# A change to a kernel

A Trainium2 kernel in Tile for eight cores. Each change is traced through the code before it is run; then its result is given, and at the end why.

## The inputs

From the reference program:

~~~python
D_MODEL = 2048
BATCH = 1
SEQ = 512
DEPTH = 1
N_BRANCH = 4
BRANCH_WIDTH = D_MODEL // 4
LRU_WIDTH = BRANCH_WIDTH
LRU_BLOCKS = 8
LRU_BLOCK_DIM = LRU_WIDTH // LRU_BLOCKS
LRU_CONV = 4
LRU_C = 8.0
POOL_WIDTH = BRANCH_WIDTH
POOL_WINDOWS = (2, 4, 8, 16)
POOL_GROUPS = 4
POOL_GROUP_DIM = POOL_WIDTH // POOL_GROUPS
SCONV_WIDTH = BRANCH_WIDTH
SCONV_K = 3
ATTN_HEADS = 8
HEAD_DIM = BRANCH_WIDTH // ATTN_HEADS
ATTN_WIDTH = ATTN_HEADS * HEAD_DIM
Q_BLOCK = 128
D_FF = 4 * D_MODEL
EPS = 1e-6
IN_SIZES = (LRU_WIDTH, POOL_WIDTH, 3 * SCONV_WIDTH, 3 * ATTN_WIDTH, ATTN_HEADS, N_BRANCH * D_MODEL)
N_IN = sum(IN_SIZES)
kernel_name = "hybrid_gated_parallel_mixers"
_drawn_inputs = setup_float32
def setup_float32(seed: int = 0) -> dict:
    key = jax.random.key(0)
    ks = jax.random.split(key, 24)
    L, D, W = DEPTH, D_MODEL, BRANCH_WIDTH
    nrm = lambda k, shape, fan: jax.random.normal(k, shape, jnp.float32) * (fan ** -0.5)
    u = jax.random.uniform(ks[9], (L, LRU_WIDTH), jnp.float32, 0.9, 0.999)
    a0 = u ** (1.0 / LRU_C)
    return {
        "x": jax.random.normal(ks[0], (BATCH, SEQ, D), jnp.float32),
        "norm_mix_g": 1.0 + 0.1 * jax.random.normal(ks[1], (L, D), jnp.float32),
        "w_in": nrm(ks[2], (L, D, N_IN), D),
        "lru_conv_w": nrm(ks[3], (L, LRU_CONV, LRU_WIDTH), LRU_CONV),
        "lru_conv_b": 0.02 * jax.random.normal(ks[4], (L, LRU_WIDTH), jnp.float32),
        "lru_wr": nrm(ks[5], (L, LRU_BLOCKS, LRU_BLOCK_DIM, LRU_BLOCK_DIM), LRU_BLOCK_DIM),
        "lru_br": 0.02 * jax.random.normal(ks[6], (L, LRU_WIDTH), jnp.float32),
        "lru_wi": nrm(ks[7], (L, LRU_BLOCKS, LRU_BLOCK_DIM, LRU_BLOCK_DIM), LRU_BLOCK_DIM),
        "lru_bi": 0.02 * jax.random.normal(ks[8], (L, LRU_WIDTH), jnp.float32),
        "lru_lambda": jnp.log(a0) - jnp.log1p(-a0),
        "pool_w": nrm(ks[10], (L, POOL_GROUPS, POOL_GROUP_DIM, POOL_GROUP_DIM), POOL_GROUP_DIM),
        "pool_scale": 1.0 + 0.1 * jax.random.normal(ks[11], (L, POOL_WIDTH), jnp.float32),
        "sconv_w": nrm(ks[12], (L, SCONV_K, SCONV_WIDTH), SCONV_K),
        "q_norm_g": 1.0 + 0.1 * jax.random.normal(ks[13], (L, HEAD_DIM), jnp.float32),
        "k_norm_g": 1.0 + 0.1 * jax.random.normal(ks[14], (L, HEAD_DIM), jnp.float32),
        "forget_b": jax.random.uniform(ks[15], (L, ATTN_HEADS), jnp.float32, 1.0, 5.0),
        "w_branch": nrm(ks[16], (L, N_BRANCH, W, D), W),
        "w_out": nrm(ks[17], (L, D, D), D),
        "norm_mlp_g": 1.0 + 0.1 * jax.random.normal(ks[18], (L, D), jnp.float32),
        "w_mlp_up": nrm(ks[19], (L, D, D_FF), D),
        "w_mlp_down": nrm(ks[20], (L, D_FF, D), D_FF),
    }
def setup_float32(seed=0):
    import zlib
    import numpy as np
    out = dict(_drawn_inputs(seed))
    spreads = {}
    factors = {'lru_br': 45.046, 'lru_bi': 31.647, 'q_norm_g': 4.929, 'k_norm_g': 5.051}
    for name, (base, spread) in spreads.items():
        noise = np.random.default_rng([zlib.crc32(name.encode()), seed]).standard_normal(out[name].shape)
        drawn = base * np.exp(spread * noise) if base else spread * noise
        out[name] = __import__('jax').numpy.asarray(drawn.astype(out[name].dtype))
    for name, factor in factors.items():
        out[name] = (out[name] * factor).astype(out[name].dtype)
    return out
def setup_inputs():
    return {k: jnp.asarray(v).astype(jnp.bfloat16) for k, v in setup_float32(0).items()}
~~~

## The kernel

This version passes the check below.

~~~python
import contextlib
import numpy as np
import ml_dtypes
from concourse import mybir
import concourse.bass as bass
BF = mybir.dt.bfloat16
F32 = mybir.dt.float32
AF = mybir.ActivationFunctionType
OP = mybir.AluOpType
AX = mybir.AxisListType
AXS = ("core_a", "core_b", "hbm")
GROUPS = [list(range(8))]
PAT = "R p f -> S p R f"
EPS = 1e-6
def input_shard_spec():
    return {
        "x": (None, None, AXS),
        "norm_mix_g": (None, AXS),
        "norm_mlp_g": (None, AXS),
        "lru_conv_w": (None, None, AXS),
        "lru_conv_b": (None, AXS),
        "lru_br": (None, AXS),
        "lru_bi": (None, AXS),
        "lru_lambda": (None, AXS),
        "lru_wr": (None, AXS, None, None),
        "lru_wi": (None, AXS, None, None),
        "sconv_w": (None, None, AXS),
        "forget_b": (None, AXS),
        "w_branch": (None, None, None, AXS),
        "w_out": (None, None, AXS),
        "w_mlp_up": (None, None, AXS),
        "w_mlp_down": (None, None, AXS),
    }
def _consts():
    p = np.arange(128)[:, None]
    j = np.arange(128)[None, :]
    ident = (p == j).astype(np.float32)
    one = np.ones((128, 2), np.float32)
    mask = np.where(j > p, -1e30, 0.0).astype(np.float32)
    halves = np.zeros((128, 2), np.float32)
    halves[0:64, 0] = 1.0
    halves[64:128, 1] = 1.0
    cst = np.concatenate([mask, halves, one], 1).astype(ml_dtypes.bfloat16)
    bands = []
    for w in (2, 4, 8, 16):
        inside = (j - p >= 0) & (j - p < w)
        d = inside / w - ident
        d0 = inside / np.minimum(j + 1, w) - ident
        prev = ((j + 128 - p) < w) / w
        bands.append(np.concatenate([d0, prev, 0 * d, 0 * d, d, prev], 1))
    band = np.concatenate(bands, 0).astype(ml_dtypes.bfloat16)
    return ident.astype(ml_dtypes.bfloat16), cst, band
def kernel(tc, ins, outs):
    nc = tc.nc
    V, A, T, S, G = nc.vector, nc.scalar, nc.tensor, nc.sync, nc.gpsimd
    out = outs[0]
    w_in = ins["w_in"]
    id_np, cst_np, band_np = _consts()
    id_d = nc.inline_tensor(id_np, name="id_np")
    cst_d = nc.inline_tensor(cst_np, name="cst_np")
    hot_d = nc.inline_tensor(np.eye(8, dtype=np.float32).astype(ml_dtypes.bfloat16), name="hot_np")
    band_d = nc.inline_tensor(band_np, name="band_np")
    pid = S.partition_id()
    st = contextlib.ExitStack()
    with st:
        st.enter_context(tc.manual_schedule())
        P = st.enter_context(tc.tile_pool(name="P", bufs=1, side="left"))
        PS = st.enter_context(tc.tile_pool(name="PS", bufs=1, space=bass.MemoryType.PSUM))
        e1 = contextlib.ExitStack()
        E1 = e1.enter_context(tc.tile_pool(name="E1", bufs=1, side="right"))
        e2 = contextlib.ExitStack()
        E2 = e2.enter_context(tc.tile_pool(name="E2", bufs=1, side="left"))
        def mm(name):
            return PS.tile([128, 512], F32, name=name, tag="mm", bufs=4)
        def sm(name):
            return PS.tile([128, 512], F32, name=name, tag="sm", bufs=3)
        def ring(name):
            return P.tile([128, 4096], BF, name=name, tag="w8", bufs=6)
        cst = P.tile([128, 132], BF, name="cst")
        idt = P.tile([128, 128], BF, name="idt")
        ident = idt[:, :]
        ones1 = cst[:, 130:131]
        maskt = cst[:, 0:128]
        halves = cst[:, 128:130]
        gmix = P.tile([128, 2], BF, name="gmix")
        gmixf = P.tile([128, 2], F32, name="gmixf")
        prm = P.tile([128, 16], BF, name="prm")
        pf = P.tile([128, 16], F32, name="pf")
        prm2 = P.tile([128, 4], BF, name="prm2")
        pf2 = P.tile([128, 4], F32, name="pf2")
        px = P.tile([128, 8], F32, name="px")
        xTo = P.tile([128, 2, 512], BF, name="xTo")
        st1 = P.tile([128, 4], F32, name="st1")
        st1a = P.tile([128, 8, 4], F32, name="st1a")
        rs1 = P.tile([128, 4], F32, name="rs1")
        st2 = P.tile([128, 4], F32, name="st2")
        st2a = P.tile([128, 8, 4], F32, name="st2a")
        rs2 = P.tile([128, 4], F32, name="rs2")
        brW = P.tile([128, 2, 8, 256], BF, name="brW")
        woW = P.tile([128, 16, 256], BF, name="woW")
        mg = P.tile([128, 2, 512], BF, name="mg")
        x1 = P.tile([128, 2, 512], BF, name="x1")
        x1g = P.tile([128, 2, 512], BF, name="x1g")
        x1a = P.tile([128, 2, 8, 512], BF, name="x1a")
        x1n = P.tile([128, 4, 256], BF, name="x1n")
        xTa = E1.tile([128, 2, 8, 512], BF, name="xTa")
        ya = E1.tile([128, 2, 8, 512], BF, name="ya")
        mga = E1.tile([128, 2, 8, 512], BF, name="mga")
        wgs = E1.tile([128, 4, 192], BF, name="wgs")
        psl = E1.tile([128, 4], BF, name="psl")
        pslf = E1.tile([128, 4], F32, name="pslf")
        fp = E1.tile([128, 32], F32, name="fp")
        fpa = E1.tile([128, 8, 32], F32, name="fpa")
        tg = E1.tile([128, 2, 4, 512], BF, name="tg")
        xn = E2.tile([128, 4, 256], BF, name="xn", tag="xn")
        xg = E2.tile([128, 2, 512], BF, name="xg", tag="xg")
        wz = E2.tile([128, 512], BF, name="wz")
        gWv = lambda t: t[:].rearrange("p (j r c) -> p j r c", j=2, r=8)
        gW = [gWv(ring("gW0"))]
        wA = ring("wA")[:].rearrange("p (i k c) -> p i k c", i=2, k=16)
        wB = ring("wB")[:].rearrange("p (i k c) -> p i k c", i=2, k=16)
        wT = [wB[:, 0], wA[:, 0], wA[:, 1]]
        wBx = wB[:, 1].rearrange("p k c -> p (k c)")
        wbp = wBx[:, 0:1024].rearrange("p (g c) -> p g c", g=4)
        wg = wBx[:, 1024:1536].rearrange("p (g c) -> p g c", g=4)
        gW += [gWv(ring(f"gW{b}")) for b in range(1, 4)]
        wV = E2.tile([128, 16, 128], BF, name="wV")
        band = E2.tile([128, 768], BF, name="band")
        wf = E2.tile([128, 2, 8], BF, name="wf")
        hot = E2.tile([128, 8], BF, name="hot")
        wrp = E2.tile([128, 128], BF, name="wrp")
        V.memset(prm[:], 0.0)
        V.memset(prm2[:], 0.0)
        V.memset(wz[:], 0.0)
        xv = ins["x"][0].rearrange("(t p) d -> p t d", p=128)
        S.dma_start(out=xn[:], in_=xv)
        A.dma_start(out=idt[:], in_=id_d[:, :])
        col = lambda ap: ap.rearrange("o c -> c o")
        A.dma_start(out=gmix[:], in_=ins["norm_mix_g"][0].rearrange("(j p) -> p j", p=128))
        def gcols(b, j):
            src = w_in[0, :, bass.ds(pid * 256 + (4104 + b * 2048), 256)].rearrange("(r j p) c -> p r j c", j=2, p=128)
            return src[:, :, j, :]
        def wcols(c0, n=64):
            return w_in[0, :, bass.ds(pid * 64 + c0, n)].rearrange("(k p) c -> p k c", p=128)
        S.dma_start(out=gW[0][:, 0], in_=gcols(0, 0))
        S.dma_start(out=wf[:], in_=w_in[0, bass.ds(pid * 256, 256), 4096:4104].rearrange("(j p) c -> p j c", p=128))
        c1 = contextlib.ExitStack()
        cc1 = c1.enter_context(tc.collective(
            replica_groups=GROUPS,
            shared_outs=[xTa[:], ya[:], st1a[:], fpa[:], mga[:], x1a[:]], sems=12))
        sem_i = [0]
        def send(cc, dst, src):
            i = sem_i[0]
            sem_i[0] += 1
            n = cc.remote_dma_broadcast_einops(dst, src, remote_sem=cc.sems[i], repeat=PAT)
            cc.wait_inc(cc.sems[i], n, acquire=[dst])
        G.memset(wrp[:], 0.0)
        scr = mm("scr0")
        def dummy(n):
            for _ in range(n):
                T.matmul(scr[:], wz[:, 0:128], wz[:], start=True, stop=True)
        dummy(5)
        V.tensor_copy(gmixf[:], gmix[:])
        tp = []
        for j in range(2):
            t_ = PS.tile([128, 512], BF, name=f"xtp{j}", tag="sm", bufs=3)
            tp.append(t_)
            for t in range(4):
                T.transpose(t_[:, t * 128:(t + 1) * 128], xn[:, t, j * 128:(j + 1) * 128], ident)
            hv = [slice(0, 256), slice(256, 512)]
            if j == 0:
                for h in hv:
                    V.tensor_scalar(xg[:, j, h], t_[:, h], gmixf[:, j:j + 1], None, OP.mult)
                    send(cc1, xTa[:, 0, :, h], xg[:, 0, h])
                V.memset(gW[0][0:1, 1, 0, 0:1], 0.0)
                V.memset(gW[0][0:1, 1, 4, 0:1], 0.0)
                sqj = E2.tile([128, 256], BF, name="sqj")
                for t in range(4):
                    A.activation(sqj[:], xn[:, t, :], AF.Square, accum_out=st1[:, t:t + 1])
                send(cc1, st1a[:], st1[:])
            else:
                for h in hv:
                    A.activation(xg[:, j, h], t_[:, h], AF.Copy, scale=gmixf[:, j:j + 1])
                    send(cc1, xTa[:, 1, :, h], xg[:, 1, h])
                A.copy(wT[1][0:1, 0, 0:1], gmixf[0:1, 0:1])
        dummy(4)
        psfp = sm("psfp")
        for t in range(4):
            for j in range(2):
                T.matmul(psfp[:, t * 8:t * 8 + 8], xg[:, j, t * 128:(t + 1) * 128], wf[:, j, :], start=j == 0, stop=j == 1)
        V.tensor_copy(fp[:], psfp[:, 0:32])
        send(cc1, fpa[:], fp[:])
        for j in range(2):
            V.tensor_copy(xTo[:, j, :], tp[j][:])
        for q in range(2):
            S.dma_start(out=gW[0][:, 1, q * 4:(q + 1) * 4], in_=gcols(0, 1)[:, q * 4:(q + 1) * 4])
        wA5 = wT[1].rearrange("p (r j) c -> p r j c", j=2)
        for j in range(2):
            for ci, c0 in enumerate((0, 1536)):
                src = w_in[0, :, bass.ds(pid * 64 + c0, 64)].rearrange("(r j p) c -> p r j c", j=2, p=128)
                S.dma_start(out=wA5[:, :, j, ci * 64:(ci + 1) * 64], in_=src[:, :, j, :])
        S.dma_start(out=wT[2][:, :, 0:64], in_=wcols(2048))
        S.dma_start(out=wT[2][:, :, 64:128], in_=wcols(1024))
        S.dma_start(out=wV[:, :, 0:64], in_=wcols(3584))
        S.dma_start(out=wV[:, :, 64:128], in_=wcols(512))
        S.dma_start(out=hot[:], in_=hot_d[bass.ds(pid, 1), :].to_broadcast([128, 8]))
        S.dma_start(out=cst[:], in_=cst_d[:, :])
        S.dma_start(out=wrp[0:64, 0:64], in_=ins["lru_wr"][0, 0])
        S.dma_start(out=wrp[0:64, 64:128], in_=ins["lru_wi"][0, 0])
        S.dma_start(out=wT[0][:, :, 0:64], in_=wcols(2560))
        S.dma_start(out=wT[0][:, :, 64:128], in_=wcols(3072))
        S.dma_start(out=band[:], in_=band_d[bass.ds((pid // 2) * 128, 128), :])
        G.dma_start(out=prm[:, 15:16], in_=ins["forget_b"][0:1, 0:1].to_broadcast([128, 1]))
        G.dma_start(out=prm[0:64, 11:12], in_=col(ins["lru_lambda"][0:1, :]))
        G.dma_start(out=prm[0:64, 4:8], in_=ins["lru_conv_w"][0].rearrange("k c -> c k"))
        G.dma_start(out=prm[64:128, 5:8], in_=ins["sconv_w"][0].rearrange("k c -> c k"))
        G.dma_start(out=prm[0:64, 8:9], in_=col(ins["lru_conv_b"][0:1, :]))
        G.dma_start(out=prm[0:64, 9:10], in_=col(ins["lru_br"][0:1, :]))
        G.dma_start(out=prm[64:128, 9:10], in_=col(ins["lru_bi"][0:1, :]))
        for b in range(1, 4):
            for j in range(2):
                S.dma_start(out=gW[b][:, j], in_=gcols(b, j))
        BL, BU = (0, 3), (2, 1)
        for p_ in range(2):
            S.dma_start(out=brW[0:64, p_], in_=ins["w_branch"][0, BL[p_]].rearrange("(r q) c -> q r c", q=64))
            if p_ == 0:
                S.dma_start(out=brW[64:128, p_], in_=ins["w_branch"][0, BU[p_]].rearrange("(r q) c -> q r c", q=64))
            else:
                S.dma_start(out=wg, in_=ins["pool_w"][0].rearrange("g i j -> i g j"))
                S.dma_start(out=wbp, in_=ins["w_branch"][0, 1].rearrange("(g p) c -> p g c", p=128))
        S.dma_start(out=woW[:], in_=ins["w_out"][0].rearrange("(k p) c -> p k c", p=128))
        KT = [(R, j) for j in range(2) for R in range(8)]
        def proj(i, name):
            ps = mm(name)
            for n, (R, j) in enumerate(KT):
                T.matmul(ps[:], wT[i][:, R * 2 + j, :], xTa[:, j, R, :], start=n == 0, stop=n == 15)
            return ps
        g0 = [[mm(f"g0{h}{c}") for c in range(2)] for h in range(2)]
        def gate0(j, h):
            for c, R in [(c, R) for q in range(0, 8, 4) for c in range(2) for R in range(q, q + 4)]:
                    T.matmul(g0[h][c][:, 0:256], gW[0][:, j, R, c * 128:(c + 1) * 128], xTa[:, j, R, h * 256:(h + 1) * 256],
                             start=j == 0 and R == 0, stop=j == 1 and R == 7)
        gate0(0, 0)
        gate0(0, 1)
        V.tensor_reduce(rs1[:], st1a[:].rearrange("p r t -> p t r"), AX.X, OP.add)
        V.tensor_scalar(rs1[:], rs1[:], 1.0 / 2048, EPS, OP.mult, OP.add)
        A.activation(rs1[:], rs1[:], AF.Sqrt)
        V.reciprocal(rs1[:], rs1[:])
        rb = E2.tile([128, 2, 4, 128], BF, name="rb")
        rhi = P.tile([128, 4], BF, name="rhi")
        rlo = P.tile([128, 4], BF, name="rlo")
        def spread(dst, hi, lo, src, n=4):
            V.tensor_copy(hi[:], src)
            V.tensor_tensor(lo[:], src, hi[:], OP.subtract)
            for h, s_ in enumerate((hi, lo)):
                V.tensor_copy(dst[:, h].rearrange("p a (b c) -> p (a b) c", b=n // 4),
                              s_[:].unsqueeze(2).to_broadcast([128, n, 512 // n]))
        def rows(ps, sp, parts=2):
            for t in range(4):
                for h in range(parts):
                    T.matmul(ps[:, t * 128:(t + 1) * 128], sp[:, h, t, :], ident, start=h == 0, stop=h == parts - 1)
        V.tensor_copy(rhi[:], rs1[:])
        V.tensor_copy(rb[:, 0], rhi[:].unsqueeze(2).to_broadcast([128, 4, 128]))
        vpad = E2.tile([128, 4, 128], BF, name="vpad")
        zpad = E2.tile([128, 4, 128], BF, name="zpad")
        kh = E2.tile([128, 512], BF, name="kh")
        CX = E2.tile([128, 516], BF, name="CX")
        pw = P.tile([128, 8], F32, name="pw")
        G.memset(vpad[:], 0.0)
        G.memset(zpad[:], 0.0)
        G.memset(wgs[:], 0.0)
        G.memset(kh[:], 0.0)
        qh = E2.tile([128, 512], BF, name="qh")
        G.memset(qh[64:128, :], 0.0)
        G.memset(qh[64:65, :], 1.0)
        G.memset(qh[96:97, :], 1.0)
        G.memset(CX[:], 0.0)
        V.memset(pw[:], -0.5)
        G.dma_start(out=prm2[0:64, 0:1], in_=col(ins["q_norm_g"][0:1, :]))
        G.dma_start(out=prm2[64:128, 0:1], in_=col(ins["k_norm_g"][0:1, :]))
        G.dma_start(out=prm2[:, 2:4], in_=ins["norm_mlp_g"][0].rearrange("(j p) -> p j", p=128))
        G.dma_start(out=psl[:], in_=ins["pool_scale"][0].rearrange("(g p) -> p g", p=128))
        gate0(1, 0)
        psr = sm("psr")
        rows(psr, rb, 1)
        rsb = E1.tile([128, 512], F32, name="rsb")
        A.copy(rsb[:], psr[:])
        gate0(1, 1)
        z0 = []
        for h in range(2):
            z = E1.tile([128, 512], F32, name=f"z0{h}", tag="zt", bufs=2)
            z0.append(z)
            for c in range(2):
                V.tensor_tensor(z[:, c * 256:(c + 1) * 256], g0[h][c][:, 0:256], rsb[:, h * 256:(h + 1) * 256], OP.mult)
        ps2 = proj(1, "psT2")
        gcx = E2.tile([128, 512], BF, name="gcx")
        xcx = E2.tile([128, 512], BF, name="xcx")
        gbx = E2.tile([128, 512], BF, name="gbx")
        up_ = slice(64, 128)
        lo = slice(0, 64)
        V.tensor_tensor(CX[lo, 3:515], ps2[lo, :], rsb[lo, :], OP.mult)
        V.tensor_tensor(gcx[up_, :], ps2[up_, :], rsb[up_, :], OP.mult)
        V.tensor_copy(pf[:], prm[:])
        V.tensor_scalar(px[:, 0:1], pf[:, 15:16], -1.0, None, OP.mult)
        A.activation(px[:, 1:2], pf[:, 11:12], AF.Softplus, scale=-1.0)
        V.tensor_scalar(px[:, 2:3], pf[:, 9:10], 0.5, None, OP.mult)
        V.tensor_scalar(px[:, 1:2], px[:, 1:2], -4.0, None, OP.mult)
        ps3 = proj(2, "psT3")
        V.tensor_tensor(xcx[up_, :], ps3[lo, :], rsb[lo, :], OP.mult)
        V.tensor_tensor(CX[up_, 3:515], gcx[up_, :], xcx[up_, :], OP.mult)
        V.tensor_tensor(gbx[up_, :], ps3[up_, :], rsb[up_, :], OP.mult)
        psv = mm("psV").rearrange("p (t c) -> p t c", t=4)
        for t in range(4):
            for n, (R, j) in enumerate(KT):
                T.matmul(psv[:, t, :], xTa[:, j, R, t * 128:(t + 1) * 128], wV[:, R * 2 + j, :],
                         start=n == 0, stop=n == 15)
        Pm = [E2.tile([128, (Q + 1) * 128], BF, name=f"Pm{Q}") for Q in range(4)]
        sst = E2.tile([128, 12], F32, name="sst")
        def att_s(Q):
            n = (Q + 1) * 128
            ps = (mm if Q == 3 else sm)(f"psS{Q}")
            d, qs = Q * 128, qh[:, Q * 128:n]
            T.matmul(ps[:, 0:n], qs, kh[:, 0:n], start=True, stop=True)
            V.tensor_tensor(ps[:, d:n], ps[:, d:n], maskt, OP.add)
            V.tensor_reduce(sst[:, Q:Q + 1], ps[:, 0:n], AX.X, OP.max, negate=True)
            A.activation(Pm[Q][:], ps[:, 0:n], AF.Exp, bias=sst[:, Q:Q + 1], accum_out=sst[:, 4 + Q:5 + Q])
        def att_n(Q):
            V.reciprocal(sst[:, 8 + Q:9 + Q], sst[:, 4 + Q:5 + Q])
            V.tensor_scalar(Pm[Q][:], Pm[Q][:], sst[:, 8 + Q:9 + Q], None, OP.mult)
        PTa = E2.tile([128, 4, 512], BF, name="PTa")
        def att_t(Q):
            n = (Q + 1) * 128
            pt = PS.tile([128, 512], BF, name=f"psPT{Q}", tag="sm", bufs=3)
            for K in range(Q + 1):
                T.transpose(pt[:, K * 128:(K + 1) * 128], Pm[Q][:, K * 128:(K + 1) * 128], ident)
            A.copy(PTa[:, 0:Q + 1, Q * 128:n], pt[:, 0:n].rearrange("p (k q) -> p k q", q=128))
        yy = PS.tile([128, 512], F32, name="yy", tag="yy", bufs=1)
        def att_v():
            for K in range(3, -1, -1):
                T.matmul(yy[:, K * 128:512], vpad[:, K, :], PTa[:, K, K * 128:512],
                         start=False, stop=K == 0, skip_group_check=K > 0)
        def fold():
            pt = PS.tile([128, 512], BF, name="pswg", tag="sm", bufs=3)
            for g in range(4):
                T.transpose(pt[:, g * 128:(g + 1) * 128], wg[:, g, :], ident)
            for g in range(4):
                A.activation(wgs[:, g, 64:192], pt[:, g * 128:(g + 1) * 128], AF.Copy, scale=pslf[:, g:g + 1])
        def fold2(g):
            pw_ = sm(f"psf{g}")
            for r in range(2):
                T.matmul(pw_[:, r * 256:(r + 1) * 256], wgs[:, g, r * 64:r * 64 + 128], wbp[:, g, :], start=True, stop=True)
            A.copy(brW[64:128, 1, 2 * g:2 * g + 2, :].rearrange("p r c -> p (r c)"), pw_[64:128, :])
        def pool_b():
            for s in range(4):
                n = (512, 256, 256, 128)[s]
                o = 0 if s == 0 else 512
                T.matmul(yy[:, s * 128:s * 128 + n], zpad[:, s, :], band[:, o:o + n],
                         start=s == 0, stop=False, skip_group_check=s > 0)
        ym = E2.tile([128, 2, 512], BF, name="ym", tag="xg")
        U = E2.tile([128, 512], F32, name="U")
        Ub = E2.tile([128, 512], BF, name="Ub")
        def conv(part):
            if part == 0:
                V.tensor_scalar(U[:], CX[:, 3:515], pf[:, 7:8], pf[:, 8:9], OP.mult, OP.add)
            for k in ((0,), (1, 2))[part]:
                V.scalar_tensor_tensor(U[:], CX[:, k:k + 512], pf[:, 4 + k:5 + k], U[:], OP.mult, OP.add)
            if part == 1:
                V.tensor_copy(Ub[:], U[:])
        L = lambda n: E2.tile([128, 512], F32, name=n)
        tr, aa, th, gi, a2 = L("tr"), L("aa"), L("th"), L("gi"), L("a2")
        def lru_g():
            pr = sm("psr_")
            T.matmul(pr[:], wrp[:], Ub[:], start=True, stop=True)
            A.activation(tr[:], pr[:], AF.Tanh, scale=0.5, bias=px[:, 2:3])
            A.activation(aa[lo, :], tr[lo, :], AF.Exp, scale=px[lo, 1:2], bias=px[lo, 1:2])
            A.activation(th[lo, :], tr[lo, :], AF.Tanh, scale=px[lo, 1:2], bias=px[lo, 1:2])
        def lru_m():
            V.scalar_tensor_tensor(th[lo, :], a2[lo, :], 1.0, th[lo, :], OP.add, OP.mult)
            A.activation(th[lo, :], th[lo, :], AF.Sqrt, scale=-0.25)
        def lru_s():
            V.tensor_tensor(gi[lo, :], gi[lo, :], th[lo, :], OP.mult)
            V.tensor_tensor_scan(ym[lo, 0, :], aa[lo, :], gi[lo, :], 0.0, OP.mult, OP.add)
            V.tensor_tensor(ym[up_, 0, :], U[up_, :], gbx[up_, :], OP.mult)
            send(cc1, ya[:, 0], ym[:, 0, :])
        def y1():
            A.copy(ym[:, 1, :], yy[:])
            send(cc1, ya[:, 1], ym[:, 1, :])
        gps = {}
        def gate(h, b, c, mid=None):
            if c == 0:
                gps[0] = mm(f"psg{h}{b}").rearrange("p (c t) -> p c t", c=2)
            ps = gps[0]
            for n, (R, j) in enumerate(KT):
                T.matmul(ps[:, c, :], gW[b][:, j, R, c * 128:(c + 1) * 128],
                         xTa[:, j, R, h * 256:(h + 1) * 256], start=n == 0, stop=n == 15)
                if n == 8 and mid is not None:
                    mid()
        zt = {}
        def gate_z(h, b):
            z = E1.tile([128, 2, 256], F32, name=f"zt{h}{b}", tag="zt", bufs=2)
            zt[0] = z
            V.tensor_tensor(z[:], gps[0], rsb[:, h * 256:(h + 1) * 256].unsqueeze(1).to_broadcast([128, 2, 256]), OP.mult)
            A.activation(tg[:, h, b, :], z[:].rearrange("p c t -> p (c t)"), AF.Tanh, scale=0.5)
        conv(0)
        fl = E2.tile([128, 4], F32, name="fl")
        fall = E2.tile([128, 32], F32, name="fall")
        V.tensor_reduce(fall[:], fpa[:].rearrange("p r f -> p f r"), AX.X, OP.add)
        nl = E2.tile([128, 4], F32, name="nl")
        V.tensor_tensor(fall[:].rearrange("p (t h) -> p t h", h=8), fall[:].rearrange("p (t h) -> p t h", h=8),
                        hot[:].unsqueeze(1).to_broadcast([128, 4, 8]), OP.mult)
        V.tensor_reduce(fl[:], fall[:].rearrange("p (t h) -> p t h", h=8), AX.X, OP.add)
        V.tensor_tensor(fl[:], fl[:], rs1[:], OP.mult)
        A.activation(nl[:], fl[:], AF.Softplus, scale=-1.0, bias=px[:, 0:1])
        for t in range(4):
            A.activation(vpad[:, t, 0:64], psv[:, t, 0:64], AF.Copy, scale=rs1[:, t:t + 1])
            A.activation(zpad[:, t, 64:128], psv[:, t, 64:128], AF.Copy, scale=rs1[:, t:t + 1])
        for h in range(2):
            A.activation(tg[:, h, 0, :], z0[h][:], AF.Tanh, scale=0.5)
        conv(1)
        nlb = E2.tile([128, 2, 4, 128], BF, name="nlb", tag="xn")
        nhi = P.tile([128, 4], BF, name="nhi")
        nlo = P.tile([128, 4], BF, name="nlo")
        spread(nlb, nhi, nlo, nl[:])
        ps1 = proj(0, "psT1")
        T1e = E2.tile([128, 512], BF, name="T1e")
        sqq = E2.tile([128, 512], BF, name="sqq")
        V.tensor_tensor(T1e[:], ps1[:], rsb[:], OP.mult)
        V.tensor_tensor(sqq[:], T1e[:], T1e[:], OP.mult)
        V.tensor_copy(pf2[:], prm2[:])
        V.tensor_copy(pslf[:], psl[:])
        V.tensor_copy(px[:, 4:5], pf2[:, 0:1])
        V.tensor_scalar(px[lo, 4:5], pf2[lo, 0:1], 0.125, None, OP.mult)
        cum = E2.tile([128, 512], F32, name="cum")
        r64, r96 = slice(64, 65), slice(96, 97)
        psc = sm("psc")
        rows(psc, nlb)
        psn = sm("psn")
        def norms():
            for t in range(4):
                T.matmul(psn[:, t * 2:t * 2 + 2], sqq[:, t * 128:(t + 1) * 128], halves, start=True, stop=True)
            lru_g()
        gate(0, 1, 0, norms)
        rqk = E2.tile([128, 8], F32, name="rqk")
        V.tensor_scalar(rqk[:], psn[:, 0:8], 1.0 / 64, EPS, OP.mult, OP.add)
        G.tensor_tensor(rqk[:], rqk[:], pw[:], OP.pow)
        rqb = rb
        qhi = P.tile([128, 8], BF, name="qhi")
        qlo = P.tile([128, 8], BF, name="qlo")
        V.tensor_tensor_scan(cum[r64, :], qh[r64, :], psc[r64, :], 0.0, OP.mult, OP.add)
        G.tensor_copy(kh[r64, :], cum[r64, :])
        G.tensor_tensor(kh[r96, :], cum[r64, :], kh[r64, :], OP.subtract)
        V.scalar_tensor_tensor(gi[lo, :], tr[up_, :], 1.0, U[lo, :], OP.add, OP.mult)
        V.tensor_tensor(a2[lo, :], aa[lo, :], aa[lo, :], OP.mult)
        spread(rqb, qhi, qlo, rqk[:], 8)
        lru_m()
        gate(0, 1, 1)
        gate_z(0, 1)
        psx = sm("psx")
        rows(psx, rqb)
        V.scalar_tensor_tensor(qh[lo, :], T1e[lo, :], px[lo, 4:5], psx[lo, :], OP.mult, OP.mult)
        V.scalar_tensor_tensor(kh[lo, :], T1e[up_, :], px[up_, 4:5], psx[up_, :], OP.mult, OP.mult)
        gate(0, 2, 0)
        fold()
        att_s(0)
        att_s(1)
        att_n(0)
        att_s(2)
        att_n(1)
        att_s(3)
        att_n(2)
        gate(0, 2, 1)
        att_n(3)
        pool_b()
        att_t(0)
        att_t(1)
        gate_z(0, 2)
        lru_s()
        gate(0, 3, 0)
        att_t(2)
        att_t(3)
        gate(0, 3, 1)
        gate_z(0, 3)
        att_v()
        y1()
        upW = [ring(f"upW{u}") for u in range(4)]
        for u in range(1, 4):
            if u < 3:
                A.copy(upW[u][0:1, 0:1], pf[0:1, 0:1])
        e2.close()
        M = st.enter_context(tc.tile_pool(name="M", bufs=1, side="left"))
        def load_up(u):
            S.dma_start(out=upW[u][:].rearrange("p (k c) -> p k c", c=256),
                        in_=ins["w_mlp_up"][0, :, u * 256:(u + 1) * 256].rearrange("(k p) c -> p k c", p=128))
        for u in range(3):
            load_up(u)
        W = P.tile([128, 2, 512], BF, name="Wp")
        def branch(h):
            m = []
            for p_ in range(2):
                pl = mm(f"pl{h}{p_}")
                pu = mm(f"pu{h}{p_}")
                for c in range(2):
                    for R in range(8):
                        T.matmul(pl[:, c * 256:(c + 1) * 256], brW[0:64, p_, R, c * 128:(c + 1) * 128],
                                 ya[0:64, p_, R, h * 256:(h + 1) * 256], start=R == 0, stop=R == 7)
                        T.matmul(pu[:, c * 256:(c + 1) * 256], brW[64:128, p_, R, c * 128:(c + 1) * 128],
                                 ya[64:128, p_, R, h * 256:(h + 1) * 256], start=R == 0, stop=R == 7)
                a, b = W[:, 0, :], W[:, 1, :]
                dst = mg[:, h, :]
                if p_ == 0:
                    V.scalar_tensor_tensor(dst, tg[:, h, BL[p_], :], 1.0, pl[:], OP.add, OP.mult)
                else:
                    V.scalar_tensor_tensor(b, tg[:, h, BL[p_], :], 1.0, pl[:], OP.add, OP.mult)
                    V.tensor_tensor(dst, dst, b, OP.add)
                V.scalar_tensor_tensor(a, tg[:, h, BU[p_], :], 1.0, pu[:], OP.add, OP.mult)
                V.tensor_tensor(dst, dst, a, OP.add)
            send(cc1, mga[:, h], mg[:, h, :])
        def wout(h):
            ps = mm(f"pw{h}").rearrange("p (c t) -> p c t", c=2)
            for ct in range(2):
                for n, (R, j) in enumerate(KT):
                    T.matmul(ps[:, ct, :], woW[:, R * 2 + j, ct * 128:(ct + 1) * 128],
                             mga[:, h, R, j * 256:(j + 1) * 256], start=n == 0, stop=n == 15)
            hs = slice(h * 256, (h + 1) * 256)
            V.scalar_tensor_tensor(x1[:, :, hs], ps, 0.5, xTo[:, :, hs], OP.mult, OP.add)
            for ct in range(2):
                V.tensor_scalar(x1g[:, h, ct * 256:(ct + 1) * 256], x1[:, ct, hs], pf2[:, 2 + ct:3 + ct], None, OP.mult)
            send(cc1, x1a[:, h], x1g[:, h, :])
        def wout_stat(h):
            for t in range(2):
                tt = h * 2 + t
                xp = PS.tile([128, 256], BF, name=f"xp{tt}", tag="sm", bufs=3)
                for ct in range(2):
                    T.transpose(xp[:, ct * 128:(ct + 1) * 128], x1[:, ct, tt * 128:(tt + 1) * 128], ident)
                A.activation(mg[:, 0, 0:256], xp[:], AF.Square, accum_out=st2[:, tt:tt + 1])
                A.copy(x1n[:, tt, :], xp[:])
        fold2(0)
        fold2(1)
        gate(1, 1, 0)
        fold2(2)
        fold2(3)
        gate(1, 1, 1)
        gate_z(1, 1)
        branch(0)
        gate(1, 2, 0)
        gate(1, 2, 1)
        gate_z(1, 2)
        gate(1, 3, 0)
        V.tensor_copy(upW[3][0:1, 0:1], pf[0:1, 0:1])
        wout(0)
        load_up(3)
        gate(1, 3, 1)
        gate_z(1, 3)
        branch(1)
        wout_stat(0)
        late = {}
        def up(h, u):
            ps = mm(f"pup{h}{u}").rearrange("p (c t) -> p c t", c=2)
            for i in range(2):
                f = u * 2 + i
                for n, (R, j) in enumerate(KT):
                    T.matmul(ps[:, i, :], upW[u][:, (R * 2 + j) * 256 + i * 128:(R * 2 + j) * 256 + (i + 1) * 128],
                             x1a[:, h, R, j * 256:(j + 1) * 256], start=n == 0, stop=n == 15)
            rl = P.tile([128, 512], BF, name=f"rl{h}{u}", tag="rl", bufs=2)
            A.activation(rl[:], ps.rearrange("p c t -> p (c t)"), AF.Relu)
            o = late["hown"][:, h, u // 2, (u % 2) * 512:(u % 2 + 1) * 512]
            V.tensor_tensor(o, rl[:], rl[:], OP.mult)
        hown = M.tile([128, 2, 2, 1024], BF, name="hown")
        oo = M.tile([128, 4, 256], BF, name="oo")
        late["hown"] = hown
        up(0, 0)
        up(0, 1)
        wout(1)
        c1.close()
        e1.close()
        LT = st.enter_context(tc.tile_pool(name="LT", bufs=1, side="right"))
        ha = LT.tile([128, 2, 2, 8, 1024], BF, name="ha")
        og = LT.tile([128, 4, 8, 256], BF, name="og")
        dW = [(ring if q < 2 else lambda n: LT.tile([128, 4096], BF, name=n))(f"dW{q}")[:].rearrange("p (k c) -> p k c", c=256)
              for q in range(4)]
        cc2 = st.enter_context(tc.collective(
            replica_groups=GROUPS, shared_outs=[ha[:], og[:], st2a[:]], sems=11, stream="late"))
        sem_i[0] = 0
        send(cc2, ha[:, 0, 0], hown[:, 0, 0, :])
        for q in range(4):
            S.dma_start(out=dW[q], in_=ins["w_mlp_down"][0, q * 2048:(q + 1) * 2048, :].rearrange("(k p) c -> p k c", p=128))
        up(0, 2)
        wout_stat(1)
        send(cc2, st2a[:], st2[:])
        up(0, 3)
        send(cc2, ha[:, 0, 1], hown[:, 0, 1, :])
        V.tensor_reduce(rs2[:], st2a[:].rearrange("p r t -> p t r"), AX.X, OP.add)
        V.tensor_scalar(rs2[:], rs2[:], 1.0 / 2048, EPS, OP.mult, OP.add)
        V.reciprocal(rs2[:], rs2[:])
        up(1, 0)
        up(1, 1)
        send(cc2, ha[:, 1, 0], hown[:, 1, 0, :])
        up(1, 2)
        up(1, 3)
        send(cc2, ha[:, 1, 1], hown[:, 1, 1, :])
        for t in range(4):
            h, tt = t // 2, t % 2
            ps = mm(f"pd{t}")
            held = None
            cuts = (0, 128, 192, 256) if t == 3 else (0, 256)
            for c in range(len(cuts) - 1):
                cs = slice(cuts[c], cuts[c + 1])
                pc = ps[:, cs] if c == 0 else mm(f"pd3{c}")[:, cs]
                n = 0
                for ch in range(2):
                    for R in range(8):
                        for i in range(4):
                            T.matmul(pc, ha[:, h, ch, R, i * 256 + tt * 128:i * 256 + (tt + 1) * 128],
                                     dW[R // 2][:, R % 2 * 8 + ch * 4 + i, cs], start=n == 0, stop=n == 63)
                            n += 1
                if t == 3:
                    fin = V.scalar_tensor_tensor(oo[:, t, cs], pc, rs2[:, t:t + 1], x1n[:, t, cs], OP.mult, OP.add)
                    send(cc2, og[:, t, :, cs], oo[:, t, cs])
                    if held is not None:
                        held_st = S.dma_start(out=held[0], in_=held[1])
                        tc.add_manual_dep(held_st.ins, fin.ins.name, mybir.DependencyInfo(
                            mybir.DependencyClass.Sync, mybir.DependencyReason.DATA), reason="behind the last exchange")
                        held = None
                    ov = out[0, t * 128:(t + 1) * 128, :].rearrange("p (r c) -> p r c", r=8)[:, :, cs]
                    if c == 1:
                        held = (ov, og[:, t, :, cs])
                    else:
                        S.dma_start(out=ov, in_=og[:, t, :, cs])
            if t == 3:
                continue
            V.scalar_tensor_tensor(oo[:, t, :], ps[:, 0:256], rs2[:, t:t + 1], x1n[:, t, :], OP.mult, OP.add)
            send(cc2, og[:, t], oo[:, t, :])
            S.dma_start(out=out[0, t * 128:(t + 1) * 128, :], in_=og[:, t].rearrange("p r c -> p (r c)"))
~~~

## The check

Each version is built for the chip and then run in the instruction-level simulator with its race detector on. The run must end, and the outputs must be finite and agree with the reference within bounds. A version can fail by a data race, a semaphore race, a deadlock, NaN or inf, wrong values, a read of memory that it has not written, or a refusal by the build. The simulator fills memory that was never written with NaN and refuses most reads of bytes that still belong to an earlier tile. Tile gives a tile its slot at its first write; tiles of one tag take their slots in the order in which the code first writes them, while other ready work may be reordered; a deadlock over slots is found when the kernel is built. The race detector takes semaphore waits and drains, with what follows from them, as order. Queue order serves between TensorE's matmuls and transposes, except in the row-tile case below; on another engine it does not order a compute instruction's write after an earlier compute instruction's read, whatever the distance. It also counts as data races, when nothing orders them, two engines on one PSUM bank and 32-partition quadrant, reads included; two matmuls from different row tiles of one tiling mode into one bank and quadrant; and two Pool instructions in which different Q7 cores both read or both write the same 16 partitions, the cores being counted from each operand's start partition. A wait on an engine's compute instruction covers its earlier compute instructions. Most reads of SBUF or PSUM bytes last written under another tensor's name are refused, padding included.

## Change 1, to the kernel above

~~~diff
--- before.py
+++ after.py
@@ -74,8 +74,10 @@
             return PS.tile([128, 512], F32, name=name, tag="mm", bufs=4)
         def sm(name):
             return PS.tile([128, 512], F32, name=name, tag="sm", bufs=3)
+        SLOT = {"gW0": 0, "wA": 1, "wB": 2, "gW1": 3, "gW2": 4, "gW3": 5,
+                "upW0": 0, "upW1": 1, "upW2": 2, "upW3": 3, "dW0": 4, "dW1": 5}
         def ring(name):
-            return P.tile([128, 4096], BF, name=name, tag="w8", bufs=6)
+            return P.tile([128, 4096], BF, name=name, tag=f"w8{SLOT[name]}", bufs=1)
         cst = P.tile([128, 132], BF, name="cst")
         idt = P.tile([128, 128], BF, name="idt")
         ident = idt[:, :]
@@ -375,6 +377,7 @@
             A.activation(aa[lo, :], tr[lo, :], AF.Exp, scale=px[lo, 1:2], bias=px[lo, 1:2])
             A.activation(th[lo, :], tr[lo, :], AF.Tanh, scale=px[lo, 1:2], bias=px[lo, 1:2])
         def lru_m():
+            V.tensor_tensor(a2[lo, :], aa[lo, :], aa[lo, :], OP.mult)
             V.scalar_tensor_tensor(th[lo, :], a2[lo, :], 1.0, th[lo, :], OP.add, OP.mult)
             A.activation(th[lo, :], th[lo, :], AF.Sqrt, scale=-0.25)
         def lru_s():
@@ -421,15 +424,15 @@
         nhi = P.tile([128, 4], BF, name="nhi")
         nlo = P.tile([128, 4], BF, name="nlo")
         spread(nlb, nhi, nlo, nl[:])
+        V.tensor_copy(pf2[:], prm2[:])
+        V.tensor_copy(pslf[:], psl[:])
+        V.tensor_copy(px[:, 4:5], pf2[:, 0:1])
+        V.tensor_scalar(px[lo, 4:5], pf2[lo, 0:1], 0.125, None, OP.mult)
         ps1 = proj(0, "psT1")
         T1e = E2.tile([128, 512], BF, name="T1e")
         sqq = E2.tile([128, 512], BF, name="sqq")
         V.tensor_tensor(T1e[:], ps1[:], rsb[:], OP.mult)
         V.tensor_tensor(sqq[:], T1e[:], T1e[:], OP.mult)
-        V.tensor_copy(pf2[:], prm2[:])
-        V.tensor_copy(pslf[:], psl[:])
-        V.tensor_copy(px[:, 4:5], pf2[:, 0:1])
-        V.tensor_scalar(px[lo, 4:5], pf2[lo, 0:1], 0.125, None, OP.mult)
         cum = E2.tile([128, 512], F32, name="cum")
         r64, r96 = slice(64, 65), slice(96, 97)
         psc = sm("psc")
@@ -450,17 +453,14 @@
         G.tensor_copy(kh[r64, :], cum[r64, :])
         G.tensor_tensor(kh[r96, :], cum[r64, :], kh[r64, :], OP.subtract)
         V.scalar_tensor_tensor(gi[lo, :], tr[up_, :], 1.0, U[lo, :], OP.add, OP.mult)
-        V.tensor_tensor(a2[lo, :], aa[lo, :], aa[lo, :], OP.mult)
         spread(rqb, qhi, qlo, rqk[:], 8)
-        lru_m()
         gate(0, 1, 1)
-        gate_z(0, 1)
         psx = sm("psx")
         rows(psx, rqb)
         V.scalar_tensor_tensor(qh[lo, :], T1e[lo, :], px[lo, 4:5], psx[lo, :], OP.mult, OP.mult)
         V.scalar_tensor_tensor(kh[lo, :], T1e[up_, :], px[up_, 4:5], psx[up_, :], OP.mult, OP.mult)
+        gate_z(0, 1)
         gate(0, 2, 0)
-        fold()
         att_s(0)
         att_s(1)
         att_n(0)
@@ -470,11 +470,13 @@
         att_n(2)
         gate(0, 2, 1)
         att_n(3)
+        lru_m()
+        fold()
         pool_b()
         att_t(0)
         att_t(1)
+        lru_s()
         gate_z(0, 2)
-        lru_s()
         gate(0, 3, 0)
         att_t(2)
         att_t(3)
@@ -483,15 +485,13 @@
         att_v()
         y1()
         upW = [ring(f"upW{u}") for u in range(4)]
-        for u in range(1, 4):
-            if u < 3:
-                A.copy(upW[u][0:1, 0:1], pf[0:1, 0:1])
+        A.copy(upW[1][0:1, 0:1], pf[0:1, 0:1])
         e2.close()
         M = st.enter_context(tc.tile_pool(name="M", bufs=1, side="left"))
         def load_up(u):
             S.dma_start(out=upW[u][:].rearrange("p (k c) -> p k c", c=256),
                         in_=ins["w_mlp_up"][0, :, u * 256:(u + 1) * 256].rearrange("(k p) c -> p k c", p=128))
-        for u in range(3):
+        for u in range(2):
             load_up(u)
         W = P.tile([128, 2, 512], BF, name="Wp")
         def branch(h):
@@ -539,6 +539,8 @@
         gate(1, 1, 0)
         fold2(2)
         fold2(3)
+        A.copy(upW[2][0:1, 0:1], pf[0:1, 0:1])
+        load_up(2)
         gate(1, 1, 1)
         gate_z(1, 1)
         branch(0)
~~~

### Trace

1. The diff, hunk by hunk.
- `ring`: the tag `w8` with 6 slots becomes six tags `w80`..`w85` with one slot each. `SLOT` pairs gW0/upW0, wA/upW1, wB/upW2, gW1/upW3, gW2/dW0, gW3/dW1.
- `lru_m`: gains `a2 = aa*aa` on Vector as its first line.
- The `pf2`, `pslf` and `px[:, 4:5]` copies move ahead of `proj(0, "psT1")`.
- The old `a2` line and the early `lru_m()` go; `gate_z(0, 1)` moves behind the `qh`/`kh` writes; `fold()` leaves its place ahead of `att_s(0)`.
- `lru_m()` and `fold()` now follow `att_n(3)`; `lru_s()` precedes `gate_z(0, 2)`.
- Only upW1 gets an early one-element copy; the first load loop covers u = 0, 1.
- The upW2 copy and `load_up(2)` come after `fold2(3)`.

2. Names and space. `ring` is called with gW0, wA, wB, gW1..gW3, upW0..upW3, and dW0 and dW1 (`ring if q < 2`). All twelve are keys of `SLOT`, so no KeyError. Each tile is 4096 x 2 = 8192 bytes per partition; six tags of one slot hold 49152 bytes, as six slots of one tag did.

3. Slot pairs: is each earlier tile's last accessor ahead, in program order, of the later tile's first write?
- upW0 over gW0: last reads are in `gate0(1, 1)`; first write is `load_up(0)`, after `y1()`. Ahead.
- upW1 over wA: last read is `proj(2, "psT3")`; first write is `A.copy(upW[1]...)` after `y1()`. Ahead.
- upW2 over wB: wB holds `wT[0]`, `wbp` and `wg`, read by `proj(0)`, `fold2` and `fold`. The last read is `fold2(3)`, and `A.copy(upW[2]...)` stands just below it. Ahead.
- upW3 over gW1: last read `gate(1, 1, 1)`; first write is the Vector copy after `gate(1, 3, 0)`. Ahead.
- dW0 over gW2: last read `gate(1, 2, 1)`; dW1 over gW3: last read `gate(1, 3, 1)`. The dW loads come after `up(0, 1)` and `wout(1)`. Ahead.

4. Can the upW2 copy stall Activation in a cycle? It waits for the matmuls of `fold2(3)`. Those need an "sm" slot: psf3 takes psf0's, freed by the `A.copy` in `fold2(0)`, which is ahead of the upW2 copy on Activation. The copy in `fold2(3)` itself already waits for the same matmuls. Had the copy stayed ahead of `fold2(0)`, it would have waited on matmuls blocked by later Activation copies; its new place is what avoids this. No cycle.

5. `load_up(2)` and the Sync queue. It waits on the one-element copy, hence on the release of wB. Ahead of it are `load_up(0)` and `load_up(1)`, whose slots have long been free. Behind it is `load_up(3)`, tied to the upW3 copy. The DMA overwrites the copied element and all 4096 columns, so `up(0, 2)` reads only bytes written under upW2's name. Its source `pf[0:1, 0:1]` was written by `V.tensor_copy(pf[:], prm[:])`. Nothing that `fold2(3)` needs is issued on Sync after `load_up(2)`; `wg` and `wbp` were loaded far earlier.

6. The `pf2` group. Are prm2 and psl loaded by then? Their Pool DMAs are issued before `gate0(1, 0)`, with the memset of `prm2` earlier still. Those DMAs wait for no later Vector work, so Vector may idle but cannot lock. `px[:, 4:5]` is written whole, then its lower half is scaled; its readers are the `qh`/`kh` lines, later. `pslf` is read in `fold()`, also later.

7. `lru_m` moved. The a2 operands: `aa[lo]` comes from the Exp in `lru_g`, called inside `gate(0, 1, 0, norms)`, earlier. Both inputs are SBUF fp32 at partition 0, one quadrant, legal on Vector. The next Vector line reads `a2[lo]`; the Trainium skill says a same-engine read after write is not made safe by the DRAIN alone, but Tile generates the semaphores from tracked accesses. `th` then passes Vector to Activation (Sqrt) and back to Vector in `lru_s`, all as tracked tiles. Does any reader of `th` or `a2` stand between the old and the new place? `lru_s` is the only consumer and still follows. The sign is unchanged: `th` is the tanh of a negative number, times -0.25, so the root has a nonnegative argument.

8. `gate_z(0, 1)` moved. It reads `gps[0]`, rebound only when `gate(h, b, 0)` runs. `gate(0, 2, 0)` comes after it, so it still reads psg01. Likewise `gate_z(0, 2)` after `lru_s()` still precedes `gate(0, 3, 0)`. The "zt" tiles are first written in the same order. The "mm" slot of psg01 is next needed by the fourth tile after it: psg02, psS3, psg03, then pl00 or psg11. None of them is issued before `gate_z(0, 1)`.

9. `fold()` moved: the "sm" rotation of three. The new order is psx, psS0, psS1, psS2, pswg, psPT0, psPT1, psPT2, psPT3, psf0.
- psS2 follows psx, freed by the `qh`/`kh` writes, which are ahead of `att_s(0)`.
- pswg follows psS0, freed by Exp 0.
- psPT0 follows psS1 and psPT1 follows psS2, freed by Exps 1 and 2.
- psPT2 follows pswg, freed by the four activations in `fold()`, which sit ahead of `att_t(0)`'s copy on Activation.
- psPT3 follows psPT0, freed by its copy; psf0 follows psPT1.
Each release is issued before the write that needs it, so the rotation closes.

10. Cross-engine loop after `att_n(3)`. Vector: reciprocal and scale of Pm3, then a2, then th. Activation: Sqrt (needs th), four fold activations (need the transposes), copies of psPT0 and psPT1. Tensor: fold transposes, `pool_b`, `att_t(0)`. Tensor needs `wg`, `zpad`, `band` and Pm0/Pm1, all earlier. Nothing on Vector before th waits for an Activation instruction after Sqrt. No cycle.

11. `yy` accumulation. `pool_b` starts the bank with `start=s == 0`; `att_v` still follows without start. The fold transposes go to a "sm" bank and so leave yy's bits alone.

12. `ym` and sends. `ym` (tag "xg") is still first written in `lru_s`, before `y1`. The send order stays xTa, st1a, xTa, fpa, `ya[:, 0]`, `ya[:, 1]`, mga, x1a: twelve indices against `sems=12`. All E2 readers, `lru_s` included, remain ahead of `e2.close()`.

13. Weighing. No fault was found. The riskiest new access is the upW2 write over wB, whose `wbp` still feeds `fold2`: the one-slot tag makes it wait for `fold2(3)`, and `A.copy(upW[2][0:1, 0:1], pf[0:1, 0:1])` standing after `fold2(3)` keeps that wait from blocking the Activation copies that `fold2` needs. The remaining risk lies in the reordered Activation and Vector streams, where steps 9 and 10 show no cycle. The forecast is a pass.

Verdict before the run: it passes the check (chance of passing: 88 in 100).

### Result

The version passed the check.

## Why change 1 passed

A near version deadlocked:

~~~text
concourse.bass_interp.DeadlockException: Deadlock detected!
Tile upW2_780 (needed by I-783, InstTensorCopy from kernel.py::490) is waiting for a slot of tag 'w82' of pool 'P' (bufs=1); all of that tag's slots are held by wB_147.
Tile psf3_821 (needed by I-822, InstMatmult from kernel.py::353) is waiting for a slot of tag 'sm' of pool 'PS' (bufs=3); all of that tag's slots are held by psf0_792, psf1_796, psf2_817.
If the tiles on a line above must be live at the same time, raise bufs= for their tag or give some of them another tag.
Core 0, ins I-790, InstDMACopy from kernel.py::494 deadlocked waiting for instruction I-783, InstTensorCopy from kernel.py::490 to complete in instruction I-790
[cut]
~~~

From that version to this one:

~~~diff
--- before.py
+++ after.py
@@ -486,7 +486,5 @@
         y1()
         upW = [ring(f"upW{u}") for u in range(4)]
-        for u in range(1, 4):
-            if u < 3:
-                A.copy(upW[u][0:1, 0:1], pf[0:1, 0:1])
+        A.copy(upW[1][0:1, 0:1], pf[0:1, 0:1])
         e2.close()
         M = st.enter_context(tc.tile_pool(name="M", bufs=1, side="left"))
@@ -494,5 +492,5 @@
             S.dma_start(out=upW[u][:].rearrange("p (k c) -> p k c", c=256),
                         in_=ins["w_mlp_up"][0, :, u * 256:(u + 1) * 256].rearrange("(k p) c -> p k c", p=128))
-        for u in range(3):
+        for u in range(2):
             load_up(u)
         W = P.tile([128, 2, 512], BF, name="Wp")
@@ -542,4 +540,6 @@
         fold2(2)
         fold2(3)
+        A.copy(upW[2][0:1, 0:1], pf[0:1, 0:1])
+        load_up(2)
         gate(1, 1, 1)
         gate_z(1, 1)
~~~

Every ring tag now has one slot, so a new ring tile's first write must wait for the last reader of the one tile it replaces. The dangerous pair is `upW2` over `wB`: `wB` carries `wbp`, which `fold2(0)` to `fold2(3)` still read. Here `A.copy(upW[2][0:1, 0:1], pf[0:1, 0:1])` and `load_up(2)` stand after `fold2(3)`, so when Activation reaches that copy the "sm" releases it depends on are already behind it.

In the near version the loop issued the upW2 copy right after `y1()`. The message shows the cycle: upW2_780, needed by I-783 (a copy), waits for tag 'w82', held by wB_147; psf3_821 waits for an "sm" slot, all held by psf0_792, psf1_796, psf2_817. Those are freed by the `A.copy` in `fold2`, which sat behind the stalled upW2 copy on Activation. So the matmuls of `fold2(3)`, the last readers of `wbp`, never ran. The load I-790 merely waited on I-783.

The deciding rule, from the message and the code: under `tc.manual_schedule()`, an instruction that claims a slot must not precede, on its in-order queue, work needed to free that slot. The Trainium skill gives Activation's strict FIFO.

On a chip. No chip run of this version is shown, and a pass in the simulator leaves that open.

The trace in hindsight. The forecast was right, and step 4 decided it: it describes the cycle of the near version, with upW2 waiting for `fold2(3)` and its matmuls blocked by later Activation copies.

Step 4 says "psf3 takes psf0's". With three slots and psf0, psf1, psf2 ahead of it, that agrees with the message's holders.

Step 8 says "the fourth tile after it: psg02, psS3, psg03, then pl00 or psg11". Recounted, the fourth is psg11, since `gate(1, 1, 0)` precedes `branch(0)`; the conclusion stands.

Step 12 says "twelve indices against `sems=12`". Recount of `cc1`: xTa four, st1a one, fpa one, ya two, mga two, x1a two, so twelve.

Step 7 says "`lru_s` is the only consumer" of `th` or `a2`. That is loose: `lru_s` reads `th` but not `a2`, whose only reader is the next line of `lru_m`, which moved with it; the conclusion stands.

The pass settles the check's doubts in steps 9 and 10 over slots and cross-engine order.

To carry over. When a shared pool tag is split into one-slot tags, find the last reader of each replaced tile and check that, under `tc.manual_schedule()`, the new tile's first write is not issued, on an in-order engine, ahead of work that this reader needs.
